# A change to a kernel

A Trainium2 kernel in raw Bass. Each change is traced through the code before it is run; then its result is given, and at the end why.

## The inputs

From the reference program:

~~~python
D_MODEL = 2048
BATCH = 1
SEQ = 256
DEPTH = 2
MIX_WIDTH = D_MODEL
RWKV_WIDTH = MIX_WIDTH // 2
RWKV_HEAD = 64
RWKV_HEADS = RWKV_WIDTH // RWKV_HEAD
DECAY_LORA = 64
ICLR_LORA = 64
VRES_LORA = 32
GATE_LORA = 128
ATTN_WIDTH = MIX_WIDTH - RWKV_WIDTH
ATTN_HEAD = 128
ATTN_HEADS = ATTN_WIDTH // ATTN_HEAD
MOBA_BLOCK = 256
MOBA_TOPK = 3
QUERY_CHUNK = 16
ROPE_THETA = 10000.0
D_FF = 4 * D_MODEL
NORM_EPS = 1e-6
LNX_EPS = 64e-5
N_SHIFT = 3 * RWKV_WIDTH + DECAY_LORA + ICLR_LORA + GATE_LORA
N_IN = N_SHIFT + 3 * ATTN_WIDTH
kernel_name = 'hybrid_rwkv7_moba_sandwich'
_drawn_inputs = setup_inputs
def setup_inputs(seed: int = 0) -> dict:
    key = jax.random.key(seed)
    ks = iter(jax.random.split(key, 32))
    nrm = lambda shape, scale: jax.random.normal(next(ks), shape, jnp.float32) * scale
    gain = lambda shape: 1.0 + nrm(shape, 0.05)
    unif = lambda shape: jax.random.uniform(next(ks), shape, jnp.float32)
    L, Lv, C = DEPTH, DEPTH - 1, RWKV_WIDTH
    return {
        'x': nrm((BATCH, SEQ, D_MODEL), 1.0),
        'norm_mix_pre': gain((L, D_MODEL)),
        'norm_mix_post': gain((L, D_MODEL)),
        'norm_mlp_pre': gain((L, D_MODEL)),
        'norm_mlp_post': gain((L, D_MODEL)),
        'w_in': nrm((L, D_MODEL, N_IN), D_MODEL ** -0.5),
        'w_in_vres': nrm((Lv, D_MODEL, VRES_LORA), D_MODEL ** -0.5),
        'shift_mu': unif((L, N_SHIFT)),
        'shift_mu_vres': unif((Lv, VRES_LORA)),
        'decay_w0': nrm((L, C), 0.5),
        'decay_w2': nrm((L, DECAY_LORA, C), 0.5 * DECAY_LORA ** -0.5),
        'iclr_a0': nrm((L, C), 0.5),
        'iclr_a2': nrm((L, ICLR_LORA, C), 0.5 * ICLR_LORA ** -0.5),
        'vres_v0': nrm((Lv, C), 0.5),
        'vres_v2': nrm((Lv, VRES_LORA, C), 0.5 * VRES_LORA ** -0.5),
        'gate_g2': nrm((L, GATE_LORA, C), GATE_LORA ** -0.5),
        'k_k': 0.85 + nrm((L, C), 0.05),
        'k_a': gain((L, C)),
        'r_k': nrm((L, RWKV_HEADS, RWKV_HEAD), 0.1),
        'lnx_gain': gain((L, C)),
        'lnx_bias': nrm((L, C), 0.01),
        'w_out': nrm((L, MIX_WIDTH, D_MODEL), MIX_WIDTH ** -0.5),
        'w_up': nrm((L, D_MODEL, D_FF), D_MODEL ** -0.5),
        'w_down': nrm((L, D_FF, D_MODEL), D_FF ** -0.5),
    }
def setup_inputs(seed=0):
    import zlib
    import numpy as np
    out = dict(_drawn_inputs(seed))
    spreads = {}
    factors = {'k_k': 4.206, 'lnx_bias': 5.364}
    for name, (base, spread) in spreads.items():
        noise = np.random.default_rng([zlib.crc32(name.encode()), seed]).standard_normal(out[name].shape)
        drawn = base * np.exp(spread * noise) if base else spread * noise
        out[name] = __import__('jax').numpy.asarray(drawn.astype(out[name].dtype))
    for name, factor in factors.items():
        out[name] = (out[name] * factor).astype(out[name].dtype)
    return out
~~~

## The kernel

This version passes the check below. Parts that the changes do not touch are left out, as marked.

~~~python
from contextlib import ExitStack
import numpy as np
import concourse.bass as bass
from concourse import mybir
F32 = mybir.dt.float32
F32R = mybir.dt.float32r
I8 = mybir.dt.uint8
ALU = mybir.AluOpType
ACT = mybir.ActivationFunctionType
AX = mybir.AxisListType
P = 128
SEQ = 256
# ... lines 13 to 16 left out
HEAD = 64
# ... lines 18 to 21 left out
CHUNK = 64
NCH = SEQ // CHUNK
VRES = 32
# ... lines 25 to 28 left out
SCALE = P ** -0.5
LEVELS = 6
ROUND = 4
# ... lines 32 to 34 left out
OUT_SLOTS = ([(0, 0, 1), (0, 2, 3), (0, 8, 9), (0, 10, 11), (0, 4, 5), (0, 12, 13), (0, 6, 14), (1, 0, 1), (0, 15, 7)]
             + [(1, kt, kt + 1) for kt in range(2, KT, 2)]
             + [(nb, kt, kt + 1) for nb in (2, 3) for kt in range(0, KT, 2)])
# ... lines 38 to 44 stand in the diff
    c = np.zeros((P, NCONST), np.float32)
    row, col = np.arange(P)[:, None], np.arange(P)[None, :]
    c[:, C_ID:C_ID + P] = row == col
    c[:, C_BLK:C_BLK + P] = row // HEAD == col // HEAD
    c[:, C_ONE:C_ONE + P] = 1
# ... lines 50 to 54 left out
    half = P // 2
    freq = np.float32(10000.0) ** (-np.arange(half, dtype=np.float32) / np.float32(half))
    ang = freq[:, None] * np.arange(SEQ, dtype=np.float32)[None, :]
    c[:, C_COS:C_COS + SEQ] = np.concatenate([np.cos(ang), np.cos(ang)], 0)
    c[:, C_SIN:C_SIN + SEQ] = np.concatenate([-np.sin(ang), np.sin(ang)], 0)
    scan = np.ones((P, NCH, CHUNK + 1), np.float32)
# ... lines 61 to 72 stand in the diff
          gate_g2, k_k, k_a, r_k, lnx_gain, lnx_bias, w_out, w_up, w_down, out):
    with ExitStack() as ctx:
        def sb(name, shape, dt=F32):
            return ctx.enter_context(nc.sbuf_tensor("b_" + name, shape, dt))
        def sem(name):
            return ctx.enter_context(nc.semaphore(name))
        bank = [ctx.enter_context(nc.psum_tensor(f"gemm_bank{i}", [P, 512], F32)) for i in range(4)]
        mb = [ctx.enter_context(nc.psum_tensor(f"mix_bank{i}", [P, 512], F32)) for i in range(4)]
# ... lines 81 to 88 left out
        rx = sb("rx", [P, SEQ])
        nrm = sb("nrm", [P, 28])
        vf = sb("vf", [P, PAIRS, SEQ])
# ... lines 92 to 98 stand in the diff
        sh = sb("sh", [P, 3, SEQ])
        rn = sb("rn", [P, SEQ])
        t1 = sb("t1", [P, SEQ])
        ldc = sb("ldc", [P, NCH, CHUNK + 1])
# ... lines 103 to 108 left out
        AR = sb("AR", [P, 2, 2, P])
        ktl = sb("ktl", [P, 2, P])
        btl = sb("btl", [P, 2, P])
        tm = sb("tm", [P, 2, 3, P])
        AKV = sb("AKV", [P, 2, P])
# ... lines 114 to 119 left out
        gs = sb("gs", [P, SEQ])
        small = sb("small", [P, 16])
        spare = sb("spare", [P, 1])
        qr = sb("qr", [P, 2, SEQ])
        xs = sb("xs", [P, 2, SEQ])
        sm = sb("sm", [P, 384])
        vt = AKV
# ... lines 127 to 135 stand in the diff
                    sh[:, 1:3, :].rearrange("p a b -> p (a b)"),
                    tm[:, :, :, :].rearrange("p a b c -> p (a b c)")[:, 0:512]]
        ident = cst[:, C_ID:C_ID + P]
        blk = cst[:, C_BLK:C_BLK + P]
# ... lines 140 to 146 stand in the diff
        lo_done = sem("lo_done")
        slot_used = sem("slot_used")
        half_out = sem("half_out")
        tile_out = sem("tile_out")
# ... lines 151 to 154 left out
        first_in, const_in, gain_in, prm_in = sem("first_in"), sem("const_in"), sem("gain_in"), sem("prm_in")
        x_in = [sem(f"x_in_block{i}") for i in range(NB)]
        stage_clear, lvl_ready = sem("stage_clear"), sem("lvl_ready")
# ... lines 158 to 167 left out
        stored = sem("stored")
        l_diff, l_shift, l_tanh, l_ready = sem("l_diff"), sem("l_shift"), sem("l_tanh"), sem("l_ready")
        names = ["lw_in", "pair_done", "diffed", "shifted", "v_kept", "kk_sq", "lora_w", "lora_a", "lora_g", "lora_v",
# ... lines 171 to 178 stand in the diff
                 "nmax", "expd", "rsum", "probs", "p_turned", "p_out", "o_sum", "o_hi", "o_lo"]
        e = {n: sem("m_" + n) for n in names}
        start = {}
# ... lines 182 to 194 left out
            return turn_bank(m, kt // 2)[:, SEQ * (kt % 2):SEQ * (kt % 2) + SEQ]
        def block_cols(nb):
            return slice(512 * nb, 512 * nb + 512)
# ... lines 198 to 212 stand in the diff
            else:
                with eng.Fori(0, n) as i:
# ... lines 215 to 217 left out
        def _(sp):
            def fetch(k, d, parts):
                r = k % ROUND
                if not (isinstance(d, int) and k + 4 * d < ROUND):
                    sp.wait_ge(hi_done, k + 4 * d - ROUND + 1)
                    sp.wait_ge(lo_done, k + 4 * d - ROUND + 1)
                for a, b, src in parts:
                    sp.dma_start(raw[r][:, :, a:b], src).then_inc(landed[r], 32 // len(parts))
            def fetch_rows(k, d, parts):
                r = k % ROUND
                sp.wait_ge(hi_done, k + 4 * d - ROUND + 1)
                sp.wait_ge(lo_done, k + 4 * d - ROUND + 1)
                wide = raw[r][:, :, :].rearrange("p a b -> p (a b)").rearrange("p (k n) -> p k n", n=512)
                for a, b, src in parts:
                    sp.dma_start(wide[:, a:b, :], src).then_inc(landed[r], 32 // len(parts))
# ... lines 233 to 241 left out
            sp.dma_start(cst[:, 0:NFIRST], consts[:, 0:NFIRST]).then_inc(first_in, 16)
            for j, g in enumerate((norm_mix_pre, norm_mix_post, norm_mlp_pre, norm_mlp_post)):
                sp.dma_start(tm[32 * j:32 * j + 32, 0, 2, :],
                             g.rearrange("l (a b) -> (l a) b", b=P)).then_inc(gain_in, 16)
            for nb in range(NB):
                sp.dma_start(xt[:, :, block_cols(nb)],
# ... lines 248 to 256 stand in the diff
                for j in range(4):
                    fetch(k + j, 0, [(0, 256, w[:, SK * j:SK * j + SK, 3 * C:3 * C + 256])])
                if l == 0:
                    late_constants()
                if l:
                    k, t = start[l, "vres"]
                    sp.wait_ge(hi_done, k - ROUND + 1)
                    sp.wait_ge(lo_done, k - ROUND + 1)
# ... lines 265 to 308 left out
        def _(pool):
# ... lines 310 to 316 left out
            for l in range(DEPTH):
                rows = [(MU, shift_mu[l], 26), (W0, decay_w0[l], 8), (A0, iclr_a0[l], 8), (KK, k_k[l], 8),
# ... lines 319 to 335 left out
            def unit(l, i, n, tiles, slot, after):
# ... lines 337 to 341 left out
                for j in range(2):
                    pool.wait_ge(hi_done, slot + j + 1)
                    pool.wait_ge(lo_done, slot + j)
                    at = (start[l, "pairs"][0] + 9 + j) % ROUND
                    nc.gpsimd.tensor_tensor(wlo[at][:, :], raw[at][:, :, :].rearrange("p a b -> p (a b)"),
                                            whi[at][:, :].bitcast(F32), ALU.subtract).then_inc(lo_done, 1)
                pool.wait_ge(e["pair_done"], n + 1)
                pool.wait_ge(tile_out, tiles)
                nc.gpsimd.tensor_tensor(dsh[:, 2, :], zt[:, 2, 0:SEQ], zt[:, 2, 1:SEQ + 1],
                                        ALU.subtract).then_inc(e["diffed"], 1)
                if l:
# ... lines 353 to 357 left out
                    nc.gpsimd.tensor_tensor(xs[:, 1, :], xs[:, 1, :], xs[:, 0, :], ALU.mult).then_inc(e["v_gated"], 1)
                    pool.wait_ge(e["v_gated"], n + 1 - PAIRS)
                    nc.gpsimd.tensor_tensor(sh[:, 2, :], sh[:, 2, :], xs[:, 1, :], ALU.add).then_inc(e["v_ready"], 1)
                pool.wait_ge(e["lora_g"], n + 1)
# ... lines 362 to 370 stand in the diff
            def fetch_gain_row(m, gain):
                for nb in range(NB):
                    pool.dma_start(gain_row[nb], gain[block_cols(nb)].unsqueeze(0).to_broadcast([P, 512]))\
                        .then_inc(gain_row_in, 16)
            for l in range(DEPTH):
# ... lines 376 to 384 left out
                nc.gpsimd.memset(yof, 0.0).then_inc(clears, 1)
                fetch_gain_row(2 * l + 1, norm_mlp_post[l])
        @block.tensor
        def _(pe):
            mm, turned = nc.tensor.matmul, nc.tensor.transpose
# ... lines 390 to 476 left out
            def mixer(l, i, n, tiles, fill, more=True):
# ... lines 478 to 486 left out
                mm(mb[2][:, 0:SEQ], lw[:, 1, :], lact[:, 1, :], start=True, stop=True).then_inc(e["lora_g"], 1)
# ... lines 488 to 494 left out
                mm(mb[3][:, SEQ:2 * SEQ], blk, t1[:, :], start=True, stop=True).then_inc(e["bonus_sum"], 1)
# ... lines 496 to 500 left out
                pe.wait_ge(e["scaled"], 4 * n + 4)
                for u in range(2):
# ... lines 503 to 509 stand in the diff
                    for src, cols in ((ktl, slice(0, 256)), (btl, slice(256, 512))):
                        for h in range(2):
                            hs = slice(HEAD * h, HEAD * h + HEAD)
                            ar = AR[hs, u, :, :].rearrange("p a b -> p (a b)")
# ... lines 514 to 560 stand in the diff
                        pe.wait_ge(e["s_out"], (NCH - 1) * n + c)
                        mm(mb[0][rows, 0:P], AR[:, u, 0, rows], St[:, c, :], start=True,
                           stop=True).then_inc(e["r_sum"], 1)
                        fill(1)
                        wait_alone(pe, e["r_out"], (NCH - 1) * n + c)
# ... lines 566 to 572 stand in the diff
                           skip_group_check=True)
                    if c == 0:
# ... lines 575 to 581 stand in the diff
                           stop=True).then_inc(e["s_sum"], 1)
                    if c % 2:
                        for h in range(2):
                            hs = slice(HEAD * h, HEAD * h + HEAD)
                            at = P * u + HEAD * h
                            mm(mb[3][:, at:at + HEAD], G[:, 2 * h + u, 1, :], tm[:, u, 2, hs], start=False,
                               stop=False, skip_group_check=True)
# ... lines 589 to 607 stand in the diff
                m.then_inc(e["p_turned"], 1)
                fill(2)
# ... lines 610 to 612 left out
                mm(mb[1][:, P:2 * P], vt[:, 1, :], pt[:, 2 * P:3 * P], start=False, stop=True).then_inc(e["o_sum"], 1)
# ... lines 614 to 621 left out
            for l in range(DEPTH):
# ... lines 623 to 646 left out
                def filler(ticks, end):
                    at = [0]
                    def fill(m):
                        ticks(at[0], min(end, at[0] + m))
                        at[0] = min(end, at[0] + m)
# ... lines 652 to 702 left out
        def _(act):
# ... lines 704 to 712 left out
            def halves(k, d, tiles, b0, n=2):
# ... lines 714 to 774 left out
            def mixer(l, i, n, tiles, step, finish, more=True):
                V = n + 1
                half = lambda c: drv[:, l, bass.ds(c + i, 1)]
# ... lines 778 to 783 left out
                f(ta[:, :], mb[1][:, 0:SEQ], ACT.Tanh, bias=half(HALF + 8), scale=0.5).then_inc(e["a_tanh"], 1)
                if l:
                    act.wait_ge(e["lora_v"], V - PAIRS)
                    f(xs[:, 0, :], mb[3][:, 0:SEQ], ACT.Tanh, bias=half(HALF + 16), scale=0.5).then_inc(e["v_tanh"], 1)
# ... lines 788 to 790 left out
                f(eC[:, :], cs[:, :, CHUNK], ACT.Exp).then_inc(e["e_chunk"], 1)
                step(0)
                act.wait_ge(e["lora_g"], V)
                f(gs[:, :], mb[2][:, 0:SEQ], ACT.Copy).then_inc(e["g_out"], 1)
                step(1)
                for u in range(2):
                    act.wait_ge(e["turned"], 2 * n + u + 1)
                    f(tm[:, u, :, :].rearrange("p a b -> p (a b)"), mb[u][:, 0:384], ACT.Copy)\
# ... lines 799 to 832 stand in the diff
                              accum_out=small[:, 12 + a:13 + a]).then_inc(e["expd"], 1)
                        f(spare[:, :], col_eps, ACT.Sqrt)
                act.wait_ge(e["va_turned"], V)
                f(vt[:, :, :].rearrange("p a b -> p (a b)"), mb[1][:, 0:256], ACT.Copy).then_inc(e["va_out"], 1)
                act.wait_ge(e["p_turned"], V)
                f(pt, mb[2][:, 0:384], ACT.Copy).then_inc(e["p_out"], 1)
# ... lines 839 to 841 left out
                f(small[:, 4:8], small[:, 4:8], ACT.Sqrt, bias=col_lnx, scale=1.0 / HEAD).then_inc(e["y_root"], 1)
                if more:
                    key_norms(n + 1)
                def attention_hi():
                    act.wait_ge(e["o_sum"], V)
                    f(mT[:, bass.ds(PAIRS + i, 1), 0, :], mb[1][:, 0:256].unsqueeze(1),
                      ACT.Copy).then_inc(e["o_hi"], 1)
# ... lines 849 to 860 left out
            for l in range(DEPTH):
# ... lines 862 to 876 left out
                def turn(i):
                    def finish(g):
                        halves(k + 11 + 4 * g, i * 3, t + 4 + 2 * g + i * 6, (2, 2, 0)[g + 1])
# ... lines 880 to 882 left out
                def finish(g):
                    if g < 1:
                        halves(k + 95 + 4 * g, 0, t + 46 + 2 * g, 2)
# ... lines 886 to 897 left out
                for q0, nq, kind in runs(l):
                    def quarter(q):
                        qq = q + q0
                        def up_turn(i, skip=0):
                            for g in range(2):
                                T = t + 2 * g + qq * 16 + i * 4
# ... lines 904 to 931 left out
        def _(dve):
            tt, ts, stt = nc.vector.tensor_tensor, nc.vector.tensor_scalar, nc.vector.scalar_tensor_tensor
            flat = lambda ap: ap.rearrange("p a b -> p (a b)")
# ... lines 935 to 1011 left out
            def key_norms(l, i, n):
                col = lambda c: prm[:, l, bass.ds(c + i, 1)]
# ... lines 1014 to 1020 left out
            def mixer(l, i, n, tiles, step, finish, more=True):
                V = n + 1
                col = lambda c: prm[:, l, bass.ds(c + i, 1)]
# ... lines 1024 to 1055 left out
                for u in range(2):
# ... lines 1057 to 1059 left out
                    tt(cc(AR[:, u, 1, :]), cc(sh[:, 0, toks]), eP[:, c4, 1:], ALU.mult).then_inc(e["scaled"], 1)
                dve.wait_ge(e["e_neg"], V)
                tt(flat(ktl[:, :, :]), kf[:, :], flat(eN[:, :, :]), ALU.mult).then_inc(e["scaled"], 1)
                dve.wait_ge(e["b_ready"], V)
                tt(flat(btl[:, :, :]), ta[:, :], flat(eN[:, :, :]), ALU.mult).then_inc(e["scaled"], 1)
                step(0)
                step(1)
                dve.wait_ge(e["bonus_sum"], V)
                if l:
                    dve.wait_ge(e["v_ready"], V - PAIRS)
                tt(t1[:, :], mb[3][:, SEQ:2 * SEQ], sh[:, 2, :], ALU.mult).then_inc(e["bonus_ready"], 1)
                step(2)
                for at, unit in enumerate((0, 2, 1, 3)):
                    dve.wait_ge(e["gram_sum"], 4 * n + at + 1)
                    halves = lambda ap: ap.rearrange("p (a b) -> p a b", a=2)
# ... lines 1075 to 1125 stand in the diff
                    u, rows = c // 2, slice(CHUNK * (c % 2), CHUNK * (c % 2) + CHUNK)
# ... lines 1127 to 1143 stand in the diff
                            ALU.mult).then_inc(e["s_tmp"], 1)
                        dve.wait_ge(e["s_tmp"], (NCH - 1) * n + c + 1)
                        stt(St[:, c + 1, :], St[:, c, :], eC[:, c:c + 1], Stmp, ALU.mult,
# ... lines 1147 to 1154 stand in the diff
                ts(sm[:, 0:P], sm[:, 0:P], small[:, 14:15], None, ALU.mult)
                ts(sm[:, P:3 * P], sm[:, P:3 * P], small[:, 15:16], None, ALU.mult).then_inc(e["probs"], 1)
                ys = mb[3][:, 0:256].rearrange("p (a b) -> p a b", b=HEAD)
                y4 = flat(yn[:, :, :]).rearrange("p (a b) -> p a b", b=HEAD)
                wide = lambda ap: ap.unsqueeze(2).to_broadcast([P, 4, HEAD])
                dve.wait_ge(e["y_sum"], 2 * n + 2)
                nc.vector.tensor_reduce(small[:, 0:4], ys, AX.X, ALU.add).then_inc(e["y_mean"], 1)
                dve.wait_ge(e["y_mean"], 2 * n + 1)
                ts(small[:, 0:4], small[:, 0:4], 1.0 / HEAD, None, ALU.mult).then_inc(e["y_mean"], 1)
                dve.wait_ge(e["y_mean"], 2 * n + 2)
                tt(y4, ys, wide(small[:, 0:4]), ALU.subtract).then_inc(e["y_cen"], 1)
                dve.wait_ge(e["y_sq"], V)
                nc.vector.tensor_reduce(small[:, 4:8], flat(ysq[:, :, :]).rearrange("p (a b) -> p a b", b=HEAD),
                                        AX.X, ALU.add).then_inc(e["y_var"], 1)
# ... lines 1169 to 1180 left out
                dve.wait_ge(e["y_gain"], V)
                tt(yf[:, :], mb[0][:, 0:SEQ], gs[:, :], ALU.mult).then_inc(e["y_scaled"], 1)
                dve.wait_ge(e["y_scaled"], V)
                tt(yf[:, :], yf[:, :], t1[:, :], ALU.add).then_inc(e["y_gated"], 1)
# ... lines 1185 to 1189 left out
                tt(mT[:, bass.ds(i, 1), 1, :], yf[:, :].unsqueeze(1), mT[:, bass.ds(i, 1), 0, :].bitcast(F32),
                   ALU.subtract).then_inc(e["pair_done"], 1)
                step(9)
            dve.wait_ge(gain_turned, 1)
# ... lines 1194 to 1204 stand in the diff
                for l in range(DEPTH):
                    pl = lambda c, n=8: prm[:, l, c:c + n]
                    ts(drv[:, l, HALF:HALF + 24], pl(W0, 24), 0.5, None, ALU.mult)
                    ts(drv[:, l, HKA:HKA + 8], pl(KA), 0.5, None, ALU.mult)
                    ts(drv[:, l, OMKA:OMKA + 8], pl(KA), -0.5, 1.0, ALU.mult, ALU.add)
                    ts(drv[:, l, NKK:NKK + 8], pl(KK), -1.0, None, ALU.mult)
                    tt(drv[:, l, KK2:KK2 + 8], pl(KK), pl(KK), ALU.mult).then_inc(drv_ready, 1)
# ... lines 1212 to 1214 left out
            for l in range(DEPTH):
# ... lines 1216 to 1227 left out
                for j in range(2 + l):
                    rows = slice(0, P if j < 2 else VRES)
# ... lines 1230 to 1237 left out
                def place(g):
# ... lines 1239 to 1243 left out
                def turn(i):
                    def finish(g):
                        sums(t + 4 + 2 * g + i * 6, (2, 2, 0)[g + 1], place((1, 2, 0)[g + 1]))
                    def step(j):
                        if j == 0:
                            dve.wait_ge(lo_done, k + 8 + LEAD + i * 12)
                        lo(k + 8 + j + LEAD, i * 3)
# ... lines 1251 to 1253 left out
                def finish(g):
                    if g < 1:
                        sums(t + 46 + 2 * g, 2, place(g + 2))
                def step(j):
                    if j == 0:
                        dve.wait_ge(lo_done, k + 92 + LEAD)
                    if j < 10:
                        lo(k + 92 + j + LEAD)
# ... lines 1262 to 1277 left out
                for q0, nq, kind in runs(l):
                    def quarter(q):
                        qq = q + q0
                        def up_turn(i, first=False):
                            for g in range(2):
# ... lines 1283 to 1285 left out
                                T = t + 2 * g + qq * 16 + i * 4
# ... lines 1287 to 1297 left out
                                for b in range(2):
                                    dve.wait_ge(up_hi, M + b + 1)
                                    at = bass.ds(i * 4 + 2 * g + b, 1)
# ... lines 1301 to 1307 left out
                        def add_block(i, odd):
                            for u in range(2):
# ... lines 1310 to 1313 left out
                                at = yt[:, u, bass.ds(i * 1024 + 512 * odd, 512)]
# ... lines 1315 to 1345 left out
def kernel(**inputs):
# ... lines 1347 to 1349 left out
    consts, levels = shape_constants()
# ... lines 1351 to 1359 left out
~~~

## The check

Each version is built for the chip and then run in the instruction-level simulator with its race detector on. The run must end, and the outputs must be finite and agree with the reference within bounds. A version can fail by a data race, a semaphore race, a deadlock, NaN or inf, wrong values, a read of memory that it has not written, or a refusal by the build. The simulator fills memory that was never written with NaN and refuses most reads of bytes that still belong to an earlier tile.

## Change 1, to the kernel above

~~~diff
--- before.py
+++ after.py
@@ -38,7 +38,7 @@
 OUT_END = (8, 15, 23, 31)
 MU, MU_V, W0, A0, V0, KK, KA, RK, LG, LB, NPRM = 0, 26, 27, 35, 43, 51, 59, 67, 75, 83, 91
 HALF, HKA, OMKA, NKK, KK2, NDRV = 0, 24, 32, 40, 48, 56
-C_ID, C_BLK, C_ONE, C_COL, C_GRAM, C_CAUS, C_COS, C_SIN, C_SCAN = 0, 128, 256, 384, 388, 644, 1028, 1284, 1540
+C_ID, C_BLK, C_ONE, C_COL, C_GRAM, C_CAUS, C_COS, C_SIN, C_ID2, C_SCAN = 0, 128, 256, 384, 388, 644, 1028, 1284, 1540, 1604
 NCONST = C_SCAN + NCH * (CHUNK + 1)
 NFIRST = C_GRAM
 def shape_constants():
@@ -61,12 +61,12 @@
     scan[:, :, 0] = 0
     c[:, C_SCAN:C_SCAN + NCH * (CHUNK + 1)] = scan.reshape(P, -1)
     c[:, C_COL:C_COL + 4] = [SHIFT, -SHIFT, EPS, LNX_EPS]
-    levels = np.zeros((P, LEVELS, 2, P // 2), np.float32)
+    row, col = row % CHUNK, np.arange(CHUNK)[None, :]
+    c[:, C_ID2:C_ID2 + CHUNK] = row == col
+    levels = np.zeros((P, LEVELS, CHUNK), np.float32)
     for l in range(LEVELS):
         b = 1 << l
-        low = (row // (2 * b) == col // (2 * b)) & (row // b % 2 == 1) & (col // b % 2 == 0)
-        levels[:, l, 0] = low[:, np.arange(P) // b % 2 == 0]
-        levels[:, l, 1] = low.T[:, np.arange(P) // b % 2 == 1]
+        levels[:, l] = (row // (2 * b) == col // (2 * b)) & (row // b % 2 == 1) & (col // b % 2 == 0)
     return c, levels.reshape(P, -1)
 def trunk(nc, consts, levels, x, norm_mix_pre, norm_mix_post, norm_mlp_pre, norm_mlp_post, w_in, w_in_vres,
           shift_mu, shift_mu_vres, decay_w0, decay_w2, iclr_a0, iclr_a2, vres_v0, vres_v2,
@@ -92,7 +92,7 @@
         prm = sb("prm", [P, 3, P])
         drv = sb("drv", [P, DEPTH, NDRV])
         cst = sb("cst", [P, NCONST])
-        lvl = sb("lvl", [P, LEVELS, 2, P // 2], I8)
+        lvl = sb("lvl", [P, LEVELS, CHUNK], I8)
         lact = sb("lact", [P, 3, SEQ])
         lw = sb("lw", [P, 3, P])
         zt = sb("zt", [P, 6, SEQ + 1])
@@ -127,9 +127,10 @@
         Stmp = yf[:, 0:P]
         yof = yo[:, :, :].rearrange("p a b -> p (a b)")
         G = yof[:, 0:2048].rearrange("p (n g t) -> p n g t", n=4, g=4)
-        TT = yof[:, 2048:3072].rearrange("p (n g t) -> p n g t", n=4, g=2)
-        X = yof[:, 3072:3584].rearrange("p (n t) -> p n t", n=4)
-        pt = yof[:, 3584:3968]
+        TT = yof[:, 2048:2304].rearrange("p (n t) -> p n t", n=4)
+        YT = yof[:, 2304:2560].rearrange("p (n t) -> p n t", n=4)
+        X = yof[:, 2560:2816].rearrange("p (n t) -> p n t", n=4)
+        pt = yof[:, 2816:3200]
         yt = yof.rearrange("p (u f) -> p u f", u=2)
         junk = lambda tensor, nb, u: tensor[:, 2 * nb + u, :, :].rearrange("p a t -> p (a t)")
         gain_row = [xs[:, :, :].rearrange("p a b -> p (a b)"), qr[:, :, :].rearrange("p a b -> p (a b)"),
@@ -140,7 +141,7 @@
         ones = cst[:, C_ONE:C_ONE + P]
         col_shift, col_nshift = cst[:, C_COL:C_COL + 1], cst[:, C_COL + 1:C_COL + 2]
         col_eps, col_lnx = cst[:, C_COL + 2:C_COL + 3], cst[:, C_COL + 3:C_COL + 4]
-        dsh = yof[:, 3072:3072 + 3 * SEQ].rearrange("p (a b) -> p a b", b=SEQ)
+        dsh = yof[:, 3200:3200 + 3 * SEQ].rearrange("p (a b) -> p a b", b=SEQ)
         hp = cst[:, C_SCAN:C_SCAN + NCH * (CHUNK + 1)]
         landed = [sem(f"slot{i}_landed") for i in range(ROUND)]
         hi_done = sem("hi_done")
@@ -171,8 +172,8 @@
                  "w_tanh", "a_tanh", "g_out", "v_tanh", "ld_ready", "cum_ready", "e_pos", "e_neg", "e_chunk",
                  "kf_ready", "k2_ready", "af_ready", "v_gate", "v_diff", "v_gated", "v_ready",
                  "t1_ready", "n2_sum", "n2_root", "n2_max", "n2_inv", "kk_ready", "b_ready", "scaled",
-                 "bonus_sum", "bonus_ready", "turned", "tm_ready", "gram_sum", "gram_ready", "tt_reset",
-                 "n_turned", "level_done", "x_sum", "x_out", "t_sum", "akv_sum", "akv_out", "r_sum", "r_out",
+                 "bonus_sum", "bonus_ready", "turned", "tm_ready", "gram_sum", "gram_ready",
+                 "n_sum", "x_ready", "yt_ready", "lev_sum", "tt_ready", "akv_sum", "akv_out", "r_sum", "r_out",
                  "u_sum", "u_out", "s_sum", "s_tmp", "s_out", "y_sum", "y_mean", "y_cen", "y_sq", "y_var", "y_root",
                  "y_rinv", "y_norm", "y_turned", "y_gain", "y_bonus", "y_scaled", "y_gated", "y_hi", "x_free",
                  "swapped", "roped_c", "roped_s", "roped", "va_turned", "va_out", "score_sum", "masked", "smax",
@@ -198,15 +199,15 @@
         def wait_alone(eng, semaphore, value):
             if not isinstance(value, int):
                 value = eng.snap(eng.to_reg(value))
-            eng.wait_ge(const_in, 48)
+            eng.wait_ge(const_in, 32)
             eng.wait_ge(semaphore, value)
         def blocks(ap, lv, odd):
             dims = "p a" if len(ap.shape) == 3 else "p"
             ap = ap.rearrange(f"{dims} (n h b) -> {dims} n h b", h=2, b=1 << lv)
             return ap[:, :, :, odd, :] if dims == "p a" else ap[:, :, odd, :]
-        def packed(ap, lv):
-            dims = "p a" if len(ap.shape) == 3 else "p"
-            return ap.rearrange(f"{dims} (n b) -> {dims} n b", b=1 << lv)
+        def y_cols(w, u):
+            at = (0, 256)[w] + CHUNK * u
+            return mb[2 + w][:, at:at + CHUNK]
         def loop(eng, n, body):
             if n == 1:
                 body(0)
@@ -248,9 +249,8 @@
                              x[0].rearrange("(u p) f -> p u f", p=P)[:, :, block_cols(nb)]).then_inc(x_in[nb], 16)
             def late_constants():
                 sp.dma_start(cst[:, NFIRST:], consts[:, NFIRST:]).then_inc(const_in, 16)
-                for place, a, b in ((qr, 0, 4), (xs, 4, LEVELS)):
-                    sp.dma_start(place[:, :, :].rearrange("p a b -> p (a b)")[:, 0:P * (b - a)],
-                                 levels[:, P * a:P * b]).then_inc(const_in, 16)
+                sp.dma_start(qr[:, :, :].rearrange("p a b -> p (a b)")[:, 0:CHUNK * LEVELS],
+                             levels).then_inc(const_in, 16)
             for l in range(DEPTH):
                 w = view(w_in[l])
                 k, t = start[l, "lora"]
@@ -362,9 +362,6 @@
                 if l:
                     pool.wait_ge(e["lora_v"], n + 1 - PAIRS)
                 after()
-                for a in range(4):
-                    for b in range(2):
-                        nc.gpsimd.tensor_copy(TT[:, a, b, :], ident).then_inc(e["tt_reset"], 1)
                 if l == 0:
                     pool.wait_ge(e["shifted"], 3 * n + 3)
                     nc.gpsimd.tensor_copy(vf[:, bass.ds(i, 1), :], sh[:, 2:3, :]).then_inc(e["v_kept"], 1)
@@ -503,7 +500,7 @@
                     for a, src in enumerate((btl[:, u, :], ktl[:, u, :], sh[:, 2, P * u:P * u + P])):
                         m = turned(mb[u][:, P * a:P * a + P], src, ident)
                     m.then_inc(e["turned"], 1)
-                fill(2)
+                fill(3)
                 for u in range(2):
                     pe.wait_ge(e["bonus_ready"] if u else e["g_out"], V)
                     pe.wait_ge(e["tm_ready"], 2 * n + u + 1)
@@ -514,47 +511,45 @@
                             m = mm(mb[(2 * h + u + 2) % 4][:, cols], src[hs, u, :], ar, start=True, stop=True)
                             if src is btl:
                                 m.then_inc(e["gram_sum"], 1)
-                    fill(2)
+                    fill(3 if u else 2)
                 pe.wait_ge(e["gram_ready"], 4 * n + 4)
-                for unit in range(4):
-                    m = turned(mb[2][:, P * unit:P * unit + P], G[:, unit, 2, :], ident)
-                m.then_inc(e["n_turned"], 1)
-                fill(1)
                 for unit in range(4):
                     h, u = unit // 2, unit % 2
                     at = P * u + HEAD * h
                     m = mm(mb[3][:, at:at + HEAD], G[:, unit, 0, :], tm[:, u, 2, HEAD * h:HEAD * h + HEAD],
                            start=True, stop=True)
                 m.then_inc(e["akv_sum"], 1)
-                fill(1)
                 halves = (slice(0, CHUNK), slice(CHUNK, P))
-                def narrow(unit, half, base=0):
-                    at = base + HEAD * (unit % 2) + half.start // 2
-                    return slice(at, at + CHUNK // 2)
-                for lv in range(1, LEVELS):
+                for u in range(2):
+                    for j in range(2):
+                        for h in range(2):
+                            hs = slice(HEAD * h, HEAD * h + HEAD)
+                            m = mm(y_cols(h, u)[halves[j ^ h], :], AR[hs, u, 0, halves[j ^ h]],
+                                   btl[hs, u, halves[j ^ h]], start=True, stop=False, skip_group_check=True)
+                m.then_inc(e["n_sum"], 1)
+                for w in range(2):
+                    for u in range(2):
+                        for half in halves:
+                            mm(mb[w][half, CHUNK * u:CHUNK * u + CHUNK], ident[half, half], G[half, 2 * w + u, 2, half],
+                               start=True, stop=False, skip_group_check=True)
+                for lv in range(LEVELS):
                     for w in range(2):
-                        if lv == 1 and w == 0:
-                            wait_alone(pe, e["akv_out"], V)
-                        wait_alone(pe, e["level_done"], 2 * LEVELS * n + (2 if lv == 1 else 2 * lv - 1 + w))
-                        for unit in (2 * w, 2 * w + 1):
-                            for half in halves:
-                                m = mm(packed(mb[2 + w][half, narrow(unit, half)], lv), G[half, unit, 2, half],
-                                       blocks(TT[half, unit, 0, half], lv, 0), start=True, stop=True)
-                        m.then_inc(e["x_sum"], 1)
-                    fill(1)
-                    for w in range(2):
-                        wait_alone(pe, e["x_out"], 2 * (LEVELS - 1) * n + 2 * lv - 1 + w)
-                        for unit in (2 * w, 2 * w + 1):
+                        wait_alone(pe, e["x_ready"], 2 * LEVELS * n + 2 * lv + w + 1)
+                        if lv:
+                            wait_alone(pe, e["yt_ready"], 2 * (LEVELS - 1) * n + 2 * lv + w - 1)
+                        for u in range(2):
+                            unit = 2 * w + u
+                            old = (lambda half: YT[half, unit, :]) if lv else (lambda half: G[half, unit, 2, half])
                             if lv < LEVELS - 1:
                                 for half in halves:
-                                    mm(packed(mb[w][half, narrow(unit, half)], lv), TT[half, unit, 1, half],
-                                       blocks(X[half, unit, half], lv, 0), start=True, stop=True)
+                                    mm(blocks(y_cols(w, u)[half, :], lv, 0), old(half),
+                                       blocks(X[half, unit, :], lv, 0), start=False, stop=False, skip_group_check=True)
                             for half in halves:
-                                m = mm(packed(mb[w][half, narrow(unit, half, P)], lv), X[half, unit, half],
-                                       blocks(TT[half, unit, 1, half], lv, 1), start=True, stop=True)
-                        m.then_inc(e["t_sum"], 1)
-                    fill(1)
-                wait_alone(pe, e["level_done"], 2 * LEVELS * (n + 1))
+                                m = mm(mb[w][half, CHUNK * u:CHUNK * u + CHUNK], X[half, unit, :], old(half),
+                                       start=False, stop=lv == LEVELS - 1, skip_group_check=True)
+                        m.then_inc(e["lev_sum"], 1)
+                pe.wait_ge(e["akv_out"], V)
+                wait_alone(pe, e["tt_ready"], 2 * n + 2)
                 for c in range(NCH):
                     u, rows = c // 2, slice(CHUNK * (c % 2), CHUNK * (c % 2) + CHUNK)
                     if c:
@@ -566,7 +561,7 @@
                     rhs = Rb if c else AKV
                     for h in range(2):
                         hs = slice(HEAD * h, HEAD * h + HEAD)
-                        m = mm(mb[0][rows, P + HEAD * h:P + HEAD * h + HEAD], TT[rows, 2 * h + u, 1, rows],
+                        m = mm(mb[0][rows, P + HEAD * h:P + HEAD * h + HEAD], TT[rows, 2 * h + u, :],
                                rhs[rows, u, hs], start=True, stop=True)
                     m.then_inc(e["u_sum"], 1)
                     m = mm(mb[3][rows, P * u:P * u + P], AR[:, u, 1, rows], St[:, c, :], start=True, stop=False,
@@ -575,7 +570,7 @@
                         m.then_inc(e["x_free"], 1)
                     if c < NCH - 1:
                         mm(mb[2][:, 0:P], tm[rows, u, 1, :], tm[rows, u, 2, :], start=True, stop=False)
-                    fill(1)
+                    fill(1 if c else 2)
                     pe.wait_ge(e["u_out"], NCH * n + c + 1)
                     if c < NCH - 1:
                         mm(mb[2][:, 0:P], tm[rows, u, 0, :], U[rows, u, :], start=False,
@@ -589,19 +584,21 @@
                             m = mm(mb[3][:, at:at + HEAD], G[:, 2 * h + u, 3, :], U[:, u, hs], start=False,
                                    stop=True, skip_group_check=True)
                         m.then_inc(e["y_sum"], 1)
-                    if c == 0:
-                        pe.wait_ge(e["roped"], V)
-                        mm(mb[1][:, 0:P], qr[:, 0, 0:P], qr[:, 1, 0:P], start=True, stop=True)
-                        mm(mb[1][:, P:3 * P], qr[:, 0, P:2 * P], qr[:, 1, :], start=True,
-                           stop=True).then_inc(e["score_sum"], 1)
-                    elif c < NCH - 1:
+                    if 0 < c < NCH - 1:
                         fill(1)
+                fill(3)
+                pe.wait_ge(e["roped"], V)
+                mm(mb[1][:, 0:P], qr[:, 0, 0:P], qr[:, 1, 0:P], start=True, stop=True)
+                mm(mb[1][:, P:3 * P], qr[:, 0, P:2 * P], qr[:, 1, :], start=True,
+                   stop=True).then_inc(e["score_sum"], 1)
+                fill(2)
                 pe.wait_ge(e["masked"], V)
                 for u in range(2):
                     m = turned(mb[1][:, P * u:P * u + P], zt[:, 5, 1 + P * u:1 + P * u + P], ident)
                 m.then_inc(e["va_turned"], 1)
                 if more:
                     key_norms(n + 1)
+                fill(3)
                 pe.wait_ge(e["probs"], V)
                 for j in range(3):
                     m = turned(mb[2][:, P * j:P * j + P], sm[:, P * j:P * j + P], ident)
@@ -799,34 +796,30 @@
                         .then_inc(e["tm_ready"], 1)
                 step(2)
                 step(3)
+                finish(0)
                 act.wait_ge(e["akv_sum"], V)
                 f(AKV[:, :, :].rearrange("p a b -> p (a b)"), mb[3][:, 0:256], ACT.Copy).then_inc(e["akv_out"], 1)
                 for lv in range(1, LEVELS):
                     for w in range(2):
-                        act.wait_ge(e["x_sum"], 2 * (LEVELS - 1) * n + 2 * lv - 1 + w)
-                        f(blocks(X[:, 2 * w:2 * w + 2, :], lv, 0),
-                          packed(mb[2 + w][:, 0:P].rearrange("p (a b) -> p a b", a=2), lv),
-                          ACT.Copy).then_inc(e["x_out"], 1)
-                    if lv == 1:
-                        finish(0)
-                        step(4)
-                    if lv == 2:
-                        act.wait_ge(tile_out, tiles + 2)
-                        for a, b in ((0, 64), (64, 0)):
-                            f(xs[a:a + 64, :, :], zt[b:b + 64, 3:5, 1:SEQ + 1], ACT.Copy).then_inc(e["swapped"], 1)
-                    if lv == 3:
-                        step(5)
-                    if lv == 4:
-                        step(6)
+                        act.wait_ge(e["lev_sum"], 2 * LEVELS * n + 2 * lv - 1 + w)
+                        f(YT[:, 2 * w:2 * w + 2, :], mb[w][:, 0:P].rearrange("p (a b) -> p a b", a=2),
+                          ACT.Copy).then_inc(e["yt_ready"], 1)
                 for c in range(NCH):
                     u, rows = c // 2, slice(CHUNK * (c % 2), CHUNK * (c % 2) + CHUNK)
                     act.wait_ge(e["u_sum"], NCH * n + c + 1)
                     f(U[rows, u, :], mb[0][rows, P:2 * P], ACT.Copy).then_inc(e["u_out"], 1)
                     if c == 0:
+                        act.wait_ge(tile_out, tiles + 2)
+                        for a, b in ((0, 64), (64, 0)):
+                            f(xs[a:a + 64, :, :], zt[b:b + 64, 3:5, 1:SEQ + 1], ACT.Copy).then_inc(e["swapped"], 1)
+                    if c == 1:
+                        step(4)
+                    if c == 2:
+                        step(5)
+                    if c == 3:
+                        step(6)
+                        finish(1)
                         step(7)
-                    if c == 2:
-                        finish(1)
-                    if c == 3:
                         act.wait_ge(e["nmax"], V)
                         for a, (x0, x1) in enumerate(((0, P), (P, 3 * P))):
                             f(sm[:, x0:x1], sm[:, x0:x1], ACT.Exp, bias=small[:, 10 + a:11 + a], scale=SCALE,
@@ -1075,51 +1068,32 @@
                     tt(halves(flat(G[:, unit, :, :])), halves(mb[(unit + 2) % 4][:, :]),
                        cst[:, C_GRAM:C_GRAM + 256].unsqueeze(1).to_broadcast([P, 2, 256]),
                        ALU.mult).then_inc(e["gram_ready"], 1)
-                wait_alone(dve, e["tt_reset"], 8 * n + 8)
-                wait_alone(dve, e["n_turned"], V)
-                wait_alone(dve, e["gram_ready"], 4 * n + 4)
-                mask = lambda lv, j: packed(lvl[:, lv, j, :].unsqueeze(1).to_broadcast([P, 2, HEAD]), lv)
+                def bonus_gate():
+                    dve.wait_ge(e["g_out"], V)
+                    dve.wait_ge(e["bonus_ready"], V)
+                    stt(t1[:, :], t1[:, :], col(LB), gs[:, :], ALU.add, ALU.mult).then_inc(e["y_bonus"], 1)
+                def norm_gate():
+                    dve.wait_ge(e["y_bonus"], V)
+                    ts(gs[:, :], gs[:, :], col(LG), None, ALU.mult).then_inc(e["y_gain"], 1)
+                def rope_cos(j):
+                    dve.wait_ge(tile_out, tiles + 2)
+                    tt(qr[:, j, :], zt[:, 3 + j, 1:], cst[:, C_COS:C_COS + SEQ], ALU.mult).then_inc(e["roped_c"], 1)
+                gap = (None, lambda: finish(0), bonus_gate, norm_gate, lambda: rope_cos(0), lambda: rope_cos(1))
+                dve.wait_ge(e["n_sum"], V)
+                for lv in range(LEVELS):
+                    for w in range(2):
+                        if lv:
+                            dve.wait_ge(e["lev_sum"], 2 * LEVELS * n + 2 * lv - 1 + w)
+                        at = 256 * w
+                        tt(X[:, 2 * w:2 * w + 2, :], mb[2 + w][:, at:at + P].rearrange("p (a b) -> p a b", a=2),
+                           lvl[:, lv, :].unsqueeze(1).to_broadcast([P, 2, CHUNK]), ALU.mult).then_inc(e["x_ready"], 1)
+                    if lv:
+                        gap[lv]()
                 for w in range(2):
-                    us = slice(2 * w, 2 * w + 2)
-                    n_t = mb[2][:, 256 * w:256 * w + 256].rearrange("p (a b) -> p a b", a=2)
-                    nc.vector.copy_predicated(blocks(TT[:, us, 0, :], 0, 0), mask(0, 0), blocks(n_t, 0, 0))
-                    nc.vector.copy_predicated(blocks(TT[:, us, 1, :], 0, 1), mask(0, 1),
-                                              blocks(G[:, us, 2, :], 0, 1)).then_inc(e["level_done"], 1)
-                step(3)
-                for lv in range(1, LEVELS):
-                    for w in range(2):
-                        us = slice(2 * w, 2 * w + 2)
-                        wait_alone(dve, e["t_sum"], 2 * (LEVELS - 1) * n + 2 * lv - 1 + w)
-                        new = lambda j: packed(mb[w][:, P * j:P * j + P].rearrange("p (a b) -> p a b", a=2), lv)
-                        if lv < LEVELS - 1:
-                            nc.vector.copy_predicated(blocks(TT[:, us, 0, :], lv, 0), mask(lv, 0), new(0))
-                        nc.vector.copy_predicated(blocks(TT[:, us, 1, :], lv, 1), mask(lv, 1),
-                                                  new(1)).then_inc(e["level_done"], 1)
-                    if lv == 1:
-                        finish(0)
-                        step(4)
-                    if lv == 2:
-                        dve.wait_ge(tile_out, tiles + 2)
-                        tt(qr[:, :, :], zt[:, 3:5, 1:],
-                           cst[:, C_COS:C_COS + SEQ].unsqueeze(1).to_broadcast([P, 2, SEQ]),
-                           ALU.mult).then_inc(e["roped_c"], 1)
-                    if lv == 2:
-                        dve.wait_ge(e["g_out"], V)
-                        dve.wait_ge(e["bonus_ready"], V)
-                        stt(t1[:, :], t1[:, :], col(LB), gs[:, :], ALU.add, ALU.mult).then_inc(e["y_bonus"], 1)
-                        dve.wait_ge(e["y_bonus"], V)
-                        ts(gs[:, :], gs[:, :], col(LG), None, ALU.mult).then_inc(e["y_gain"], 1)
-                    if lv == 3:
-                        dve.wait_ge(e["swapped"], 2 * n + 2)
-                        tt(xs[:, :, :], xs[:, :, :],
-                           cst[:, C_SIN:C_SIN + SEQ].unsqueeze(1).to_broadcast([P, 2, SEQ]),
-                           ALU.mult).then_inc(e["roped_s"], 1)
-                        step(5)
-                    if lv == 4:
-                        step(6)
-                        dve.wait_ge(e["roped_c"], V)
-                        dve.wait_ge(e["roped_s"], V)
-                        tt(qr[:, :, :], qr[:, :, :], xs[:, :, :], ALU.add).then_inc(e["roped"], 1)
+                    dve.wait_ge(e["lev_sum"], 2 * LEVELS * n + 2 * LEVELS - 1 + w)
+                    tt(TT[:, 2 * w:2 * w + 2, :], mb[w][:, 0:P].rearrange("p (a b) -> p a b", a=2),
+                       cst[:, C_ID2:C_ID2 + CHUNK].unsqueeze(1).to_broadcast([P, 2, CHUNK]),
+                       ALU.add).then_inc(e["tt_ready"], 1)
                 dve.wait_ge(e["akv_out"], V)
                 dve.wait_ge(e["e_chunk"], V)
                 for c in range(NCH):
@@ -1127,17 +1101,18 @@
                     if c:
                         dve.wait_ge(e["r_sum"], (NCH - 1) * n + c)
                         tt(Rb[rows, u, :], mb[0][rows, 0:P], AKV[rows, u, :], ALU.add).then_inc(e["r_out"], 1)
+                    if c == 0:
+                        step(3)
                     if c == 1:
-                        step(7)
-                        dve.wait_ge(e["score_sum"], V)
-                        tt(sm[:, :], mb[1][:, 0:384], cst[:, C_CAUS:C_CAUS + 384], ALU.add).then_inc(e["masked"], 1)
-                        dve.wait_ge(e["masked"], V)
-                        nc.vector.tensor_reduce(small[:, 8:9], sm[:, 0:P], AX.X, ALU.max)
-                        nc.vector.tensor_reduce(small[:, 9:10], sm[:, P:3 * P], AX.X, ALU.max).then_inc(e["smax"], 1)
+                        dve.wait_ge(e["swapped"], 2 * n + 2)
+                        tt(xs[:, :, :], xs[:, :, :],
+                           cst[:, C_SIN:C_SIN + SEQ].unsqueeze(1).to_broadcast([P, 2, SEQ]),
+                           ALU.mult).then_inc(e["roped_s"], 1)
+                        dve.wait_ge(e["roped_c"], 2 * n + 2)
+                        dve.wait_ge(e["roped_s"], V)
+                        tt(qr[:, :, :], qr[:, :, :], xs[:, :, :], ALU.add).then_inc(e["roped"], 1)
                     if c == 2:
-                        dve.wait_ge(e["smax"], V)
-                        ts(small[:, 10:12], small[:, 8:10], -SCALE, None, ALU.mult).then_inc(e["nmax"], 1)
-                        finish(1)
+                        step(4)
                     if c < NCH - 1:
                         dve.wait_ge(e["s_sum"], (NCH - 1) * n + c + 1)
                         stt(Stmp, mb[2][:, 0:P], eC[:, c:c + 1], blk, ALU.mult,
@@ -1147,8 +1122,19 @@
                             ALU.add).then_inc(e["s_out"], 1)
                         if c < NCH - 2:
                             dve.wait_ge(e["s_out"], (NCH - 1) * n + c + 1)
+                step(5)
+                finish(1)
+                step(6)
+                dve.wait_ge(e["score_sum"], V)
+                tt(sm[:, :], mb[1][:, 0:384], cst[:, C_CAUS:C_CAUS + 384], ALU.add).then_inc(e["masked"], 1)
+                dve.wait_ge(e["masked"], V)
+                nc.vector.tensor_reduce(small[:, 8:9], sm[:, 0:P], AX.X, ALU.max)
+                nc.vector.tensor_reduce(small[:, 9:10], sm[:, P:3 * P], AX.X, ALU.max).then_inc(e["smax"], 1)
+                dve.wait_ge(e["smax"], V)
+                ts(small[:, 10:12], small[:, 8:10], -SCALE, None, ALU.mult).then_inc(e["nmax"], 1)
                 if more:
                     key_norms(l, i + 1, n + 1)
+                step(7)
                 dve.wait_ge(e["expd"], 2 * n + 2)
                 nc.vector.reciprocal(small[:, 14:16], small[:, 12:14]).then_inc(e["rsum"], 1)
                 dve.wait_ge(e["rsum"], V)
@@ -1194,11 +1180,10 @@
             nc.vector.tensor_copy(prm[:, 2, :], mb[1][:, 0:P]).then_inc(gain_ready, 1)
             dve.wait_ge(gain_ready, 1)
             def parameters():
-                dve.wait_ge(const_in, 48)
-                for place, a, b in ((qr, 0, 4), (xs, 4, LEVELS)):
-                    nc.vector.tensor_copy(lvl[:, a:b, :, :].rearrange("p a b c -> p (a b c)"),
-                                          flat(place[:, :, :])[:, 0:P * (b - a)]).then_inc(lvl_ready, 1)
-                dve.wait_ge(lvl_ready, 2)
+                dve.wait_ge(const_in, 32)
+                nc.vector.tensor_copy(flat(lvl[:, :, :]),
+                                      flat(qr[:, :, :])[:, 0:CHUNK * LEVELS]).then_inc(lvl_ready, 1)
+                dve.wait_ge(lvl_ready, 1)
                 dve.wait_ge(prm_turned, 1)
                 nc.vector.tensor_copy(flat(prm[:, 0:2, :]), mb[2][:, 0:256]).then_inc(prm_ready, 1)
                 dve.wait_ge(prm_ready, 1)
~~~

### Trace

1. The hunks, in order.
 - Constants: `C_ID2` of 64 columns at 1540, `C_SCAN` moves to 1604. `levels` becomes `[P, 6, 64]`, and `lvl` shrinks to match.
 - `yof` views: `TT` 2048:2304, new `YT` 2304:2560, `X` 2560:2816, `pt` 2816:3200, `dsh` 3200:3968.
 - Semaphores: `tt_reset`, `n_turned`, `level_done`, `x_sum`, `x_out`, `t_sum` go. `n_sum`, `x_ready`, `yt_ready`, `lev_sum`, `tt_ready` come.
 - `wait_alone` waits for `const_in` 32. `packed` gives way to `y_cols`: bank 2 columns 0:128 for w=0, bank 3 columns 256:384 for w=1.
 - Sync: one level load into `qr`. Pool: the identity resets go.
 - PE: the inverse is accumulated in PSUM over six levels; `fill` calls and the scores move.
 - ACT: `YT` copies replace `X` copies; swaps and steps move.
 - DVE: masked `X`, final `TT`, gates, rope and softmax move. `parameters` copies `lvl` once.

2. Do the constants and staging fit? `levels` is 6 x 64 = 384 columns, and `qr` has 512. Late loads on `const_in` are 16 + 16 = 32, matching both waits. `lvl_ready` rises once and is waited for at 1. The mask is uint8 read beside an fp32 PSUM operand; only one tensor input is in PSUM, which the VectorE rule permits.

3. Do the `yof` views overlap? The ends 2304, 2560, 2816, 3200, 3968 meet without overlap, inside the 4096 columns that `yt` implies (index up to 1024 x 4 per u if i reaches 1, the bound being left out). `dsh` no longer shares bytes with `X` or `pt`.

4. Do the level counters agree? For n=0: `n_sum` reaches 1, DVE writes `X` for w=0 and w=1, giving `x_ready` 1 and 2. PE at lv=0 waits for 1, then 2, and raises `lev_sum` to 1 and 2. ACT at lv=1 waits for 1 and 2 and raises `yt_ready` to 1 and 2. PE at lv=1 waits for `x_ready` 3 and `yt_ready` 1 at w=0. At lv=3, w=1 it waits for 8 and 6. At lv=5, w=1 it waits for 12 and 10, which are the totals of 12 and 2 x 5. DVE waits for `lev_sum` 11 and 12 before `TT`. For n=1 the bases are 12 and 10. The handshake has no cycle in the printed waits; the bodies of `step`, `fill` and `finish` are partly left out.

5. Can a level overwrite `X` or `YT` under a reader? DVE writes `X` for lv after `lev_sum` of lv-1 for that w, and ACT does likewise with `YT`; that increment sits on the last matmul reading them. PE waits for the level's own readers, DVE's `X` read of `mb[2+w]` and ACT's `YT` read of `mb[w]`, before writing again.

6. What algebra is intended? `AR^T btl` puts N in `y_cols`, with an unmasked upper part, and `ident` times `G[..., 2, half]` puts the masked N transposed in `mb[w]`. DVE picks the level's lower blocks into `X`, so the unmasked entries of Y are never used. PE then adds `old^T X` to the even column blocks of Y, and `X^T old` to the transposed copy. Both updates use `start=False` and must add to what the initial matmuls left.

7. Do those updates find their written bits set? The initial order for bank 0 is:
 `for u in range(2): for half in halves: mm(mb[w][half, CHUNK * u:...], ..., start=True, stop=False, ...)`.
 At u=0, columns 0:64 of both partition halves are written and their bits set. At u=1, `start=True` writes columns 64:128 on the same halves, which are the same quadrants. The Trainium skill, in "PSUM — Partial Sum Buffer", states that such a matmul clears bits over the entire 2 KiB bank in every quadrant it writes, and that an open group's next unflagged matmul there then overwrites. So the bits of 0:64 are clear and only 64:128 are set.

8. Does Y escape? For h=0 the calls go to bank 2: u=0 rows 0:64, u=0 rows 64:128, then u=1 rows 0:64 and 64:128, each with `start=True`. The u=1 calls clear the bits of columns 0:64. Bank 3 behaves the same with columns 256:320. All four initial sweeps precede the level loop, so no schedule changes this; `skip_group_check=True` alters no bits.

9. Follow unit 0 at lv=0. `X` is right, since clearing bits keeps data and DVE reads N. PE then issues `mm(mb[0][half, 0:64], X[half, 0, :], old(half), start=False, ...)`: bits are clear, so N transposed is replaced by `X^T N^T`. In Y the even columns are replaced by the product, so their N entries needed by later levels vanish. At lv=1 the bits are set again, but `YT` and `X` already hold the wrong values. `TT` for u=0 becomes the identity plus a damaged matrix. It enters `u_sum` at c=0 and c=1 through `TT[rows, 2 * h + u, :]`, then state, outputs and later chunks. The values remain finite products of finite data.

10. Is the removed wait on `akv_out` a second fault? PE writes `akv_sum` into bank 3 columns 0:256, then at once writes `y_cols(1, u)` in bank 3 columns 256:384. ACT copies `mb[3][:, 0:256]` after `akv_sum`, while PE now waits for `akv_out` only after all levels. Bytes are disjoint, but bank and quadrants are shared; the PSUM page says that two engines accessing one bank and quadrant at once collide, even at disjoint columns. No line orders ACT's copy against the Y writes, or against DVE's `X` read of bank 3. This is a genuine bank hazard, dependent on overlap; byte-level ordering alone would not show it.

11. Do row tiles collide in the initial Y sweep? `halves[j ^ h]` sends h=0 only to bank 2 and h=1 only to bank 3, and the two halves in `mb[w]` occupy different quadrants. These are separate.

12. Are the moved attention reads ordered? `roped_c` rises twice per pair and is waited for at 2n+2; `roped` follows `roped_s`; scores wait for `roped`; `mb[1]` was released by `tt_ready` at 2n+2. `norm_gate` waits for `y_bonus` before rewriting `gs`.

13. Weighing: the cleared bits are certain on every schedule and damage half the units from the first pair. The bank-3 overlap is the rival and would stop the run as a data race if it is reported at bank granularity. The forecast is finite but wrong outputs.

Verdict before the run: it gives wrong values (chance of passing: 20 in 100).

### Result

The version failed with a data race.

~~~text
PsumBankConflict: PSUM bank conflict (core 0): Activation READ(mix_bank3) and the earlier PE WRITE(mix_bank3) both use PSUM bank 7, partitions 0-31, and nothing orders them: the earlier instruction is PE instruction #334 and engine Activation is only synchronized with PE instructions through #326.
Prior Instruction I-2586 :  PE Matmult out=[dt.float32@mix_bank3_set+320:[[512, 64], [1, 64]]] in=[dt.float32@b_btl_set+16512:[[256, 64], [1, 64]], dt.float32@b_AR_set+33024:[[512, 64], [1, 64]]] start_tensor_calc=True stop_tensor_calc=False tile_size=(64, 64) tile_position=(64, 0)  update:S[m_n_sum]++1
Current Instruction I-8994 : ACT Activation wait:S[m_akv_sum]>=R[Activation_tmp_8933] out=[dt.float32@b_AKV_set:[[256, 128], [1, 256]]] in=[dt.float32@mix_bank3_set:[[512, 128], [1, 256]], 0, 1, 0] func=ActivationFunctionType.Copy  update:S[m_akv_out]++1
~~~

## Trying a fix

Step 10 found this: PE #334, raising `m_n_sum`, writes `mix_bank3` columns 320:384; Activation's columns-0:256 copy is ordered only through #326. `akv_out` must precede the Y writes. Steps 7 and 8 hold too: only u=0 may start each bank and quadrant.

~~~diff
--- before.py
+++ after.py
@@ -521,4 +521,5 @@
                 m.then_inc(e["akv_sum"], 1)
                 halves = (slice(0, CHUNK), slice(CHUNK, P))
+                pe.wait_ge(e["akv_out"], V)
                 for u in range(2):
                     for j in range(2):
@@ -526,5 +527,5 @@
                             hs = slice(HEAD * h, HEAD * h + HEAD)
                             m = mm(y_cols(h, u)[halves[j ^ h], :], AR[hs, u, 0, halves[j ^ h]],
-                                   btl[hs, u, halves[j ^ h]], start=True, stop=False, skip_group_check=True)
+                                   btl[hs, u, halves[j ^ h]], start=u == 0, stop=False, skip_group_check=True)
                 m.then_inc(e["n_sum"], 1)
                 for w in range(2):
@@ -532,5 +533,5 @@
                         for half in halves:
                             mm(mb[w][half, CHUNK * u:CHUNK * u + CHUNK], ident[half, half], G[half, 2 * w + u, 2, half],
-                               start=True, stop=False, skip_group_check=True)
+                               start=u == 0, stop=False, skip_group_check=True)
                 for lv in range(LEVELS):
                     for w in range(2):
@@ -549,5 +550,4 @@
                                        start=False, stop=lv == LEVELS - 1, skip_group_check=True)
                         m.then_inc(e["lev_sum"], 1)
-                pe.wait_ge(e["akv_out"], V)
                 wait_alone(pe, e["tt_ready"], 2 * n + 2)
                 for c in range(NCH):
~~~

The earlier wait places Activation's copy before every Y write and, through `n_sum`, before the DVE reads of bank 3. With u=0 alone starting, the u=1 matmuls find clear bits and overwrite, so both units keep set bits for the level updates. The new wait could deadlock only if Activation's `finish(0)` needs later DVE work, likely not, though the body of the `halves` it calls is left out. A hidden fault in the moved steps stays possible. Chance of passing: 77 in 100.

The patched version passed the check.

The pass confirms the race is gone and the outputs agree; the patched version was not run on a chip. The wait cures it, but gives up overlap: bank 2's Y matmuls and the `mb[w]` seeds wait too. The seeds could go ahead of it. The `start=u == 0` hunks were not tested alone. The forecast's "only if" is too narrow: `step(2)` and `step(3)` also precede the copy, work that PE issues after the wait would close a cycle as well as later DVE work, and calling `finish(0)` harmless guesses at left-out lines.

## Why change 1 failed

The PSUM page and the check apply one rule: two engines on one bank and quadrant need an order between them, even at disjoint columns. The original kernel issued `wait_alone(pe, e["akv_out"], V)` at `lv == 1 and w == 0`, before bank 3 was rewritten.

A chip would be harmed wherever the accesses overlap: that page measures an error and wrong read data, at disjoint columns too. How often they would overlap was not measured.

The trace in hindsight. Step 10 found the exact pair, but called it a hazard "dependent on overlap", and step 13 made it a rival "if it is reported at bank granularity". The check lists a data race among the failures without naming PSUM banks; the result files this bank conflict under it. The missing order is in the code on every schedule. The detector stops at the pair; outputs are compared only after the run ends. Ranking certain wrong values above it was therefore wrong.

Steps 7 and 8 hold by the PSUM page. One sentence of step 9 is too wide: "At lv=1 the bits are set again" holds for `mb[0]`, but in Y the lv=0 update sets only columns 0, 2, 4 and so on, so at lv=1 columns 1, 5 and so on are still clear and are overwritten too. Step 11 also credits the wrong expression: `y_cols(h, u)` picks the bank, while `halves[j ^ h]` picks the rows; its conclusion stands. In step 3, "1024 x 4 per u" should be 1024 x 2 per u, which gives the 4096 columns over both u.

The first run stopped before any outputs were compared, and the patched version has `start=u == 0` in both sweeps, so no run shows the numerical effect of the cleared bits. Step 10 also named DVE's `X` read of bank 3 beside ACT's copy; in the patched version `akv_out` holds PE before the Y sweep and `n_sum` holds DVE, so a DVE wait of its own on ACT's copy is not needed.

To carry over. When a change moves a wait past new PSUM writes, list every other engine that may still be reading or writing that bank and quadrant, whatever the columns, and find what orders it. Rank an unordered pair under a race detector ahead of wrong values that only the final comparison can show.
